# A change to a kernel

A Trainium2 kernel in raw Bass. Each change is traced through the code before it is run; then its result is given, and at the end why.

## The inputs

From the reference program:

~~~python
D_MODEL = 1024
BATCH = 1
SEQ = 512
DEPTH = 2
DEC_BATCH = 8
DEC_SEQ = 16
PAST_LEN = 512
CHUNK = 64
Q_BLOCK = 128
ROPE_THETA = 10000.0
N_DIFF_HEADS = 8
DIFF_HEAD_DIM = 64
N_SWA_HEADS = 16
N_SWA_KV_HEADS = 2
SWA_GROUP = N_SWA_HEADS // N_SWA_KV_HEADS
SWA_HEAD_DIM = 64
SWA_WINDOW = 128
SWA_BAND = SWA_WINDOW // CHUNK
D_FF = 4 * D_MODEL
DIFF_Q = N_DIFF_HEADS * 2 * DIFF_HEAD_DIM
DIFF_K = N_DIFF_HEADS * 2 * DIFF_HEAD_DIM
DIFF_V = N_DIFF_HEADS * 2 * DIFF_HEAD_DIM
SWA_Q = N_SWA_HEADS * SWA_HEAD_DIM
SWA_KV = N_SWA_KV_HEADS * SWA_HEAD_DIM
SPLIT_POINTS = (DIFF_Q, DIFF_Q + DIFF_K, DIFF_Q + DIFF_K + DIFF_V,
                DIFF_Q + DIFF_K + DIFF_V + SWA_Q,
                DIFF_Q + DIFF_K + DIFF_V + SWA_Q + SWA_KV,
                DIFF_Q + DIFF_K + DIFF_V + SWA_Q + 2 * SWA_KV,
                DIFF_Q + DIFF_K + DIFF_V + SWA_Q + 2 * SWA_KV + D_MODEL)
D_IN = DIFF_Q + DIFF_K + DIFF_V + SWA_Q + 2 * SWA_KV + 2 * D_MODEL
LN_EPS = 1e-5
def setup_inputs(seed: int = 0) -> dict:
    key = jax.random.key(seed)
    ks = jax.random.split(key, 24)
    def nrm(k, shape, scale):
        return jax.random.normal(k, shape, jnp.float32) * scale
    return {
        'x_prompt': nrm(ks[0], (BATCH, SEQ, D_MODEL), 1.0),
        'x_sample': nrm(ks[1], (DEC_BATCH, DEC_SEQ, D_MODEL), 1.0),
        'cache_diff_k': nrm(ks[2], (DEPTH, DEC_BATCH, PAST_LEN, N_DIFF_HEADS, 2, DIFF_HEAD_DIM), 1.0),
        'cache_diff_v': nrm(ks[3], (DEPTH, DEC_BATCH, PAST_LEN, N_DIFF_HEADS, 2 * DIFF_HEAD_DIM), 1.0),
        'cache_swa_k': nrm(ks[4], (DEPTH, DEC_BATCH, SWA_WINDOW, N_SWA_KV_HEADS, SWA_HEAD_DIM), 1.0),
        'cache_swa_v': nrm(ks[5], (DEPTH, DEC_BATCH, SWA_WINDOW, N_SWA_KV_HEADS, SWA_HEAD_DIM), 1.0),
        'w_in': nrm(ks[6], (DEPTH, D_MODEL, D_IN), D_MODEL ** -0.5),
        'diff_lambda_q1': nrm(ks[7], (DEPTH, DIFF_HEAD_DIM), 0.1),
        'diff_lambda_k1': nrm(ks[8], (DEPTH, DIFF_HEAD_DIM), 0.1),
        'diff_lambda_q2': nrm(ks[9], (DEPTH, DIFF_HEAD_DIM), 0.1),
        'diff_lambda_k2': nrm(ks[10], (DEPTH, DIFF_HEAD_DIM), 0.1),
        'diff_subln_g': 1.0 + nrm(ks[11], (DEPTH, 2 * DIFF_HEAD_DIM), 0.02),
        'swa_sinks': nrm(ks[12], (DEPTH, N_SWA_HEADS), 0.5),
        'w_branch_a': nrm(ks[13], (DEPTH, DIFF_V, D_MODEL), DIFF_V ** -0.5),
        'w_branch_b': nrm(ks[14], (DEPTH, SWA_Q, D_MODEL), SWA_Q ** -0.5),
        'w_o': nrm(ks[15], (DEPTH, D_MODEL, D_MODEL), BETA * D_MODEL ** -0.5),
        'ln1_g': 1.0 + nrm(ks[16], (DEPTH, D_MODEL), 0.02),
        'ln1_b': nrm(ks[17], (DEPTH, D_MODEL), 0.02),
        'w_up': nrm(ks[18], (DEPTH, D_MODEL, D_FF), D_MODEL ** -0.5),
        'w_down': nrm(ks[19], (DEPTH, D_FF, D_MODEL), BETA * D_FF ** -0.5),
        'ln2_g': 1.0 + nrm(ks[20], (DEPTH, D_MODEL), 0.02),
        'ln2_b': nrm(ks[21], (DEPTH, D_MODEL), 0.02),
    }
def setup_inputs(seed=0):
    import zlib
    import numpy as np
    out = dict(_drawn_inputs(seed))
    spreads = {}
    factors = {'diff_lambda_q1': 2.87,
     'diff_lambda_k1': 24.814,
     'diff_lambda_q2': 8.0,
     'diff_lambda_k2': 5.448,
     'diff_subln_g': 8.0,
     'swa_sinks': 27.413}
    for name, (base, spread) in spreads.items():
        noise = np.random.default_rng([zlib.crc32(name.encode()), seed]).standard_normal(out[name].shape)
        drawn = base * np.exp(spread * noise) if base else spread * noise
        out[name] = __import__('jax').numpy.asarray(drawn.astype(out[name].dtype))
    for name, factor in factors.items():
        out[name] = (out[name] * factor).astype(out[name].dtype)
    return out
~~~

## The kernel

This version passes the check below. Parts that the changes do not touch are left out, as marked.

~~~python
from contextlib import ExitStack
import concourse.bass as bass
from concourse import mybir
F32 = mybir.dt.float32
F32R = mybir.dt.float32r
BF16 = mybir.dt.bfloat16
ALU = mybir.AluOpType
ACT = mybir.ActivationFunctionType
AX_X = mybir.AxisListType.X
P = 128
D = 1024
KT = D // P
SEQ = 512
DEC_B = 8
DEC_T = 16
ROWS = SEQ + DEC_B * DEC_T
RT = ROWS // P
DEPTH = 2
CHUNK = 64
PAST = 512
HEADS = 8
DH = 64
PAIRS = 8
HALF = ROWS // 2
# ... lines 25 to 31 stand in the diff
    return {0: PLAIN_PAIRS, BRANCH_B: PLAIN_B}.get(part, 0)
PAIR_ORDER = [(part, u) for part in (GATES, BRANCH, BRANCH_B, 0, 1, 2, 3)
              for u in range(first_pair(part), FF_PAIRS)]
LAYER_PAIRS = len(PAIR_ORDER)
LAYER_SUMMED = 3 * FF_PAIRS - PLAIN_B
UP_ORDER = [(part, u) for part in range(FF_PARTS) for u in range(first_pair(part), FF_PAIRS)]
LAYER_UPS = len(UP_ORDER)
BLOCK_PARTS = (1, 2)
PAIR_RING, BLOCK_RING = 4, 16
LAYER_RING = PAIR_RING * LAYER_UPS + BLOCK_RING * len(BLOCK_PARTS)
RING_SLOTS = 4
TAKES = 9
JOB_TRANSFERS = 8
SUMS_GATES, SUMS_A, SUMS_B, SUMS_FF = range(4)
KH = KT // 2
ALPHA = (2 * DEPTH) ** 0.25
EPS = 1e-5
QK_SCALE = DH ** -0.5
NEG = -1e30
V_CHUNKS, GATE_CHUNKS, HEAD_CHUNKS, BRANCH_CHUNKS, O_CHUNKS = 8, 8, 2 * HEADS, KT + 4, 8
EARLY_CHUNKS = 6
SWA_CHUNKS = 2 + PAIRS
FF_CHUNKS = 2 * PLAIN_PAIRS + 2 * 8
AT_HEAD_0 = 0
AT_V = AT_HEAD_0 + 2
AT_GATES = AT_V + V_CHUNKS
AT_HEADS = AT_GATES + GATE_CHUNKS - 2
AT_EARLY = AT_HEADS + HEAD_CHUNKS
AT_BRANCH_A = AT_EARLY + EARLY_CHUNKS
AT_SWA = AT_BRANCH_A + KT - 2
AT_BRANCH_B = AT_SWA + SWA_CHUNKS
AT_O = AT_BRANCH_B + BRANCH_CHUNKS
AT_FF = AT_O + O_CHUNKS
CHUNKS = AT_FF + FF_CHUNKS
RAW_SLOTS = 4
AT_RING = AT_FF + 2 * PLAIN_PAIRS
FIRST_RING = PAIR_RING * (FF_PAIRS - PLAIN_PAIRS)
LAYER_RAW = CHUNKS + LAYER_RING
ROPES = 2 * HEADS + 1 + PAIRS
WINDOW_ITEMS = (0, 1, 2, 3, 4, 5, "samples 0", 6, 7, "samples 1")
PRODUCT_OF = (1, 1, 2, 2, 3, 3, 4, 5, 5, 6)
PROBS_TAKEN = (0, 0, 1, 1, 2, 2, 3, 3, 4, 5)
PRODUCTS = PRODUCT_OF[-1]
ITEMS = len(WINDOW_ITEMS)
UNIT_FIRST = (3 * P, P, P, 0)
ROW_STEPS = RT + 1
X0_PIECES = KT + 1
WARM_UP = 8
GROUPS = 2 + 2 + 2 * 2
def raw_order():
    out = []
    for l in range(DEPTH):
        out += [("chunk", l * CHUNKS + c) for c in range(AT_RING)]
        out += [("ring", l * LAYER_RING + g) for g in range(FIRST_RING)]
        out += [("chunk", l * CHUNKS + c) for c in range(AT_RING, AT_RING + 8)]
        out += [("ring", l * LAYER_RING + g) for g in range(FIRST_RING, LAYER_RING)]
        out += [("chunk", l * CHUNKS + c) for c in range(AT_RING + 8, CHUNKS)]
    return out
def ring_pair(l, part, u):
    return l * LAYER_RING + PAIR_RING * UP_ORDER.index((part, u)) + BLOCK_RING * max(0, part - 1)
# ... lines 92 to 127 left out
def build(nc, x_rows, x_cols, k_cache, v_cache, swa_kc, swa_vc, swa_k_keep, swa_v_keep, weights, cols,
# ... lines 129 to 132 left out
    with ctx:
# ... lines 134 to 169 left out
        LAST_ROWS, NEXT = (2, 3, 0, 4), (5, 6)
        DOWN_FIRST = 7
        RING = (8, 7, 0, 1)
# ... lines 173 to 285 left out
        for o, slot, cols_of in ((4, 0, slice(0, BANK)), (5, 1, slice(0, BANK)), (6, 1, slice(BANK, D))):
            for his, los in ((part_hi, part_lo), (part_hi_b, part_lo_b)):
                his[o], los[o] = w_hi[slot][:, cols_of], w_lo[slot][:, cols_of]
# ... lines 289 to 341 left out
        chunk_done = [sem(f"chunk_done{s}") for s in range(2)]
# ... lines 343 to 416 left out
        def nth(l, at_chunk, i=0):
            return l * (CHUNKS // 2) + (at_chunk // 2 + i)
# ... lines 419 to 454 left out
        def down_at(l, part):
            return nth(l, AT_FF) + (PLAIN_PAIRS if part == 0 else PLAIN_PAIRS + 4)
# ... lines 457 to 627 left out
        def _(pe):
            mm = nc.tensor.matmul
            def feature_tile(s, n, hi, lo, which, part=None, between=None, slot=None, order=None):
                slot = s if slot is None else slot
# ... lines 632 to 635 left out
                for half, k in order:
# ... lines 637 to 640 left out
                    wh, wl = w_hi[slot][:, k * P:(k + 1) * P], w_lo[slot][:, k * P:(k + 1) * P]
# ... lines 642 to 644 left out
                    if k == KT - 1:
                        last.then_inc((chunk_half_done if half == 0 else chunk_done)[s], 1)
# ... lines 647 to 652 left out
            def combined_pair(q, n, sums=None, blocks=None, t_hi=t_hi, t_lo=t_lo, first_waits=None,
# ... lines 654 to 694 left out
                product(X2, 4, (t_hi[3], t_lo[3]), False).then_inc(chunk_done[0], 1)
# ... lines 696 to 700 left out
                product(X5, 6, (t_hi[4], t_lo[4]), False).then_inc(chunk_done[1], 1)
            def up_pair(l, part, u, sums=None, waits=None, renew=None):
# ... lines 703 to 707 left out
                def product(x, o, moving, first):
                    slot, c = RING[(g + o // 2) % RING_SLOTS], o % 2 * BANK
                    for k in range(KH):
                        wh, wl = [w[slot][:, c + k * P:c + (k + 1) * P] for w in (w_hi, w_lo)]
# ... lines 712 to 743 left out
            def block_down(l, part):
# ... lines 745 to 755 left out
                def operand(o, outs, start, ready):
                    for u in range(FF_PAIRS):
                        slot, c = RING[(g + 2 * o + u // 2) % RING_SLOTS], u % 2 * BANK
# ... lines 759 to 761 left out
                        wh, wl = [w[slot][:, c:c + BANK] for w in (w_hi, w_lo)]
# ... lines 763 to 794 left out
            def row_group(n, group, hi, lo, before_k=None, between=None, before_bank=None, banks=ROW_BANKS,
# ... lines 796 to 802 left out
                for k, r in steps:
# ... lines 804 to 809 left out
                    slot = LAST_ROWS[k // 2] if between is not None else s
                    if first_slot is not None and k < 2:
                        slot = first_slot
                    if between and (r, k) in between:
                        between[r, k]()
                    wh = w_hi[slot][:, k2 * BANK:(k2 + 1) * BANK]
                    wl = w_lo[slot][:, k2 * BANK:(k2 + 1) * BANK]
# ... lines 817 to 825 left out
                    if r == RT - 1:
                        last.then_inc((chunk_half_done if k2 == 0 else chunk_done)[s], 1)
# ... lines 828 to 1095 left out
            def first_tiles(l, which, n):
                group = l * GROUPS + 4 if which else l * GROUPS
                for half in range(2):
# ... lines 1099 to 1102 left out
                    feature_tile(0, n, xt_hi, xt_lo, 0, half, slot=NEXT[0],
# ... lines 1104 to 1108 left out
                    feature_tile(1, n, xt_hi, xt_lo, 1, half, slot=NEXT[1],
                                 between={(0, 4): lambda: x_transposes(l, which, 4, 0),
                                          (0, 6): lambda: x_transposes(l, which, 4, 1)})
            def first_products():
                for k in range(KT):
                    pe.wait_ge(x_lo_ready, k + (2 if k else 1))
                    for s in range(2):
# ... lines 1116 to 1120 left out
                        for half in range(2):
# ... lines 1122 to 1127 left out
                            if k == KT - 1:
                                last.then_inc((chunk_half_done if half == 0 else chunk_done)[s], 1)
# ... lines 1130 to 1133 left out
            for l in range(DEPTH):
# ... lines 1135 to 1220 left out
                        pe.wait_ge(c11_taken, q + 1)
                        pe.wait_ge(c21_taken, q + 1)
                for v in range(2):
                    row_group(nth(l, AT_O) + 2 * v, l * GROUPS + 2 + v, act_a[0], act_a[1],
                              lambda k: pe.wait_ge(mix_ready, l * KT + k + 1),
                              three_transposes(l, 1) if v else None, None if v else o_banks_free)
                def banks_free(part, r):
                    q = pair_number(l, part, FF_PAIRS - 1)
                    if r == 3:
                        pe.wait_ge(up_taken, 2 * q + 1)
                    elif r == RT - 1:
                        pe.wait_ge(up_taken, 2 * q + 2)
                first_tiles(l, 1, nth(l, AT_FF))
                for part in range(FF_PARTS):
                    if part == 0:
                        for u in range(1, PLAIN_PAIRS):
                            for s in range(2):
                                pe.wait_ge(relu_done[s], l * PLAIN_PAIRS + u)
                                feature_tile(s, nth(l, AT_FF) + u, xt_hi, xt_lo, s)
                    for u in range(first_pair(part), FF_PAIRS):
                        if part == 0 and u == PLAIN_PAIRS:
                            waits = {s: lambda s=s: pe.wait_ge(relu_done[s], (l + 1) * PLAIN_PAIRS) for s in range(2)}
                            up_pair(l, part, u, sums_before(l, SUMS_FF), waits,
                                    lambda: pe.wait_ge(x_lo_ready, tiles_before(l, 1) + ROW_STEPS))
                        elif u == 0 and part - 1 in BLOCK_PARTS:
                            d = block_at(l, part - 1)
                            up_pair(l, part, u, None, {0: lambda: pe.wait_ge(d_taken, TAKES * d + 4),
                                                       1: lambda: pe.wait_ge(d_taken, TAKES * d + 6)})
                        else:
                            up_pair(l, part, u)
                    def down(v, between=None):
                        row_group(down_at(l, part) + 2 * v, down_group(l, part) + v, act_a[0], act_a[1],
                                  lambda k: pe.wait_ge(h_ready, l * 32 + 8 * part + (k | 1) + 1), between,
                                  (lambda r: banks_free(part, r)) if v == 0 else None,
                                  first_slot=DOWN_FIRST if v == 0 else None)
                    if part in BLOCK_PARTS:
                        block_down(l, part)
                    elif part < FF_PARTS - 1:
                        for v in range(0, 2):
                            down(v)
                    else:
                        down(0)
                        down(1, three_transposes(l + 1, 0) if l < DEPTH - 1 else {})
        @block.scalar
        def _(act):
            fn = nc.scalar.activation
            def high(s, n, slot=None, skipped=0):
                j, loads = raw_of(s, n)
                act.wait_ge(raw_loaded[j], 16 * loads)
                if slot is None:
                    if skipped < 1 or n > skipped:
                        act.wait_ge(chunk_done[s], n - skipped)
                    slot = s
                fn(w_hi[slot][:], raw[:, j, :], ACT.Copy).then_inc(w_hi_made[s], 1)
            def ring_high(g):
                j, loads = raw_of_ring(g)
                act.wait_ge(raw_loaded[j], 16 * loads)
                if g >= RING_SLOTS:
                    act.wait_ge(ring_done, g - RING_SLOTS + 1)
                l, i = divmod(g, LAYER_RING)
                slot, c = i % RING_SLOTS, slice(0, ring_cols(g))
                if i == 0:
                    act.wait_ge(ln_rows, ROW_STEPS * (l + 1))
                if i < RING_SLOTS:
                    act.wait_ge(chunk_done[slot // 3], nth(l, AT_FF) + (1 if slot < 2 else 2))
                elif FIRST_RING < i < FIRST_RING + RING_SLOTS:
                    act.wait_ge(chunk_done[slot // 3], down_at(l, 0) + (1 if slot == 1 else 4))
                fn(w_hi[RING[slot]][:, c], raw[:, j, c], ACT.Copy).then_inc(ring_hi, 1)
            def down_high(l, part, s):
                g, n = ring_pair(l, part, FF_PAIRS - 1), down_at(l, part)
                act.wait_ge(ring_done, g + (2, 4)[s])
                high(s, n, (DOWN_FIRST, 1)[s])
            def last_groups_high(n, more):
                high(0, n + 1)
                high(0, n + 2, LAST_ROWS[0])
                high(1, n + 1)
                high(1, n + 2, LAST_ROWS[1])
                high(0, n + 3, skipped=1)
                high(1, n + 3, LAST_ROWS[3])
                if more:
                    for s in range(2):
                        high(s, n + 4, NEXT[s])
            def group_high(n):
                for s, i in ((0, 1), (1, 1), (0, 2), (1, 2)):
                    high(s, n + i)
            def swap_half(l, u, s, n, scale, half):
                act.wait_ge((chunk_half_done, chunk_done)[half][s], n + 1)
                act.wait_ge(rope_added, u)
                for a in range(0, P, DH):
                    for dst, src in ((a, a + DH // 2), (a + DH // 2, a)):
                        last = fn(rope_s[dst:dst + 32, half * HALF:(half + 1) * HALF],
                                  PS[src:src + 32, bank_of(0, half), 0:HALF], ACT.Copy, scale=scale)
                last.then_inc(rope_swapped, 1)
            def swap(l, u, s, n, scale, which=0):
                act.wait_ge(chunk_done[s], n + 1)
                act.wait_ge(rope_added, u)
                for a in range(0, P, DH):
                    for dst, src in ((a, a + DH // 2), (a + DH // 2, a)):
                        last = fn(halves(rope_s[dst:dst + 32, :]), pair(which)[src:src + 32], ACT.Copy,
                                  scale=scale)
                last.then_inc(rope_swapped, 2)
            def x_high(l, which, r):
                for step, (first, end) in zip(row_steps(r), row_parts(r)):
                    act.wait_ge(ln_t_ready, tiles_before(l, which) - X0_PIECES + step)
                    fn(xt_hi[:, first:end, r * P:(r + 1) * P], transposed_tile(r)[:, first:end], ACT.Copy)\
                        .then_inc(x_hi_ready, 1)
            def head_swap(l, h, is_k, half):
                swap_half(l, l * ROPES + 2 * h + is_k, is_k, nth(l, AT_HEADS) + h, 1.0 if is_k else QK_SCALE,
                          half)
            def pair_swap(l, j, half):
                swap_half(l, l * ROPES + (2 * HEADS + 1) + j, j % 2, nth(l, AT_SWA, 1 + j // 2), QK_SCALE, half)
            def load_keys(l, h, g):
                half = DEC_B // 2 * PAST
                act.dma_start(kc[:, 4 * g:4 * g + 4, :].rearrange("p b k -> p (b k)"),
                              k_cache[l, h, :, g * half:(g + 1) * half]).then_inc(kc_loaded[g], 16)
            def load_cache(kind, l, h):
                if kind == 0:
                    for g in range(2):
                        load_keys(l, h, g)
                else:
                    act.dma_start(vc[:].rearrange("p t n -> p (t n)"), v_cache[l, h]).then_inc(vc_loaded, 16)
            def unit_exps(l, h, i):
                n, w = 4 * (l * HEADS + h) + i, (i + 1) * P
                act.wait_ge(unit_max, n + (2 if i == 0 else 1))
                act.wait_ge(unit_probs, 4 * (l * HEADS + h) + max(0, i - 1))
                first = UNIT_FIRST[i]
                for m in range(2):
                    last = fn(u_p[i % 2][:, m, 0:w], PS[:, (m if i < 2 else 2 + m), first:first + w], ACT.Exp,
# ... lines 1349 to 1395 left out
            def gate_copy(l, f):
                s, i = gate_chunk(f)
                act.wait_ge(chunk_done[s], nth(l, AT_EARLY, i) + 1)
# ... lines 1399 to 1482 left out
            def before_branch_a(l):
# ... lines 1484 to 1497 left out
                act.wait_ge(chunk_done[1], nth(l, AT_EARLY, 2) + 1)
# ... lines 1499 to 1567 left out
            def gate_b_copy(l, f):
                s, i = gate_b_chunk(f)
                act.wait_ge(chunk_done[s], nth(l, AT_BRANCH_B, i) + 1)
# ... lines 1571 to 1600 left out
            def gates_b(l):
                for f in range(4):
# ... lines 1603 to 1605 left out
                    else:
                        s, i = gate_b_chunk(f)
                        act.wait_ge(chunk_done[s], nth(l, AT_BRANCH_B, i) + 1)
# ... lines 1609 to 1668 left out
            def tb_high(l, t):
                if t == 1:
                    act.wait_ge(chunk_done[1], nth(l, AT_BRANCH_B, 1) + 1)
# ... lines 1672 to 1698 left out
            def t_high(l, which, t):
                act.wait_ge(t_ready, sums_before(l, SUMS_FF if which else SUMS_GATES) + t)
                fn(t_hi[t][:], t_full[t][:], ACT.Copy).then_inc(t_hi_ready, 1)
# ... lines 1702 to 1704 left out
            def part_highs(l, part, u, products):
# ... lines 1706 to 1708 left out
                for o in products:
# ... lines 1710 to 1716 left out
                    elif o == 4:
                        act.wait_ge(chunk_done[0], n)
                    elif o == 6 or (o == 5 and u == first):
                        act.wait_ge(chunk_done[1], n)
                    elif u == first:
                        if last_up:
                            act.wait_ge(chunk_done[0], last_up)
# ... lines 1724 to 1732 left out
            def up_seed(l, part, u, i):
# ... lines 1734 to 1747 left out
                else:
                    act.wait_ge(chunk_done[0], n + 1)
# ... lines 1750 to 1763 left out
            def ff_seed(l, part, u, i):
                q, g = pair_number(l, part, u), ring_pair(l, part, u)
                act.wait_ge(up_done, 3 * q + i + 1)
                if i < 2:
                    if part == 0 and u == PLAIN_PAIRS:
# ... lines 1769 to 1802 left out
            def gate_half(l, u, odd, part=GATES):
# ... lines 1804 to 1807 left out
                if odd:
                    act.wait_ge(chunk_done[1], n + 1)
# ... lines 1810 to 1861 left out
            def up_tile(l, u, s):
                t = l * 2 * PLAIN_PAIRS + 2 * u + s
                tile = tmp2 if s else tmp1
                act.wait_ge(chunk_done[s], nth(l, AT_FF) + u + 1)
                if u:
                    act.wait_ge(h_ready, l * 32 + 2 * u + s - 1)
                fn(halves(tile[:]), pair(s), ACT.Relu).then_inc(relu_done[s], 1)
                if u + 1 < PLAIN_PAIRS:
                    high(s, nth(l, AT_FF, 1) + u)
                act.wait_ge(relu_done[s], l * PLAIN_PAIRS + u + 1)
                fn(act_a[0][:, 2 * u + s, :], tile[:], ACT.Square).then_inc(h_hi_ready, 1)
                act.wait_ge(h_hi_ready, t + 1)
                fn(tile[:], tile[:], ACT.Square).then_inc(sq_done, 1)
# ... lines 1875 to 1885 left out
            def next_high(l, part, u, i):
                if u < FF_PAIRS - 1 or part in BLOCK_PARTS:
                    ring_high(ring_pair(l, part, u) + PAIR_RING + i)
                elif i in (1, 3):
                    down_high(l, part, i // 2)
            def up_pair(l, part, u):
                last = u == FF_PAIRS - 1
                first = u == first_pair(part)
                begun = (part, u) == (0, PLAIN_PAIRS)
# ... lines 1895 to 1937 left out
            def block_down(l, part):
                g = ring_block(l, part)
                def highs(first, end):
                    for c in range(first, end):
                        ring_high(g + c)
# ... lines 1943 to 1982 left out
                act.wait_ge(raw_loaded[s], 16)
                first_high(s, KH, KT)
            for t in range(KH, KT):
                first_x_high(t)
            for l in range(DEPTH):
                if l:
                    act.wait_ge(input_rows, l * ROW_STEPS)
                    act.dma_start(x_all[l - 1].rearrange("(r p) d -> p r d", p=P), rows[:]).then_inc(y_stored, 16)
                for s in range(2):
                    high(s, nth(l, AT_V), skipped=1)
                if l == 0:
                    act.wait_ge(small_loaded, 16 * SMALL_LOADS)
                    act.wait_ge(lam_link, 2)
                    fn(lam2, lam2, ACT.Exp).then_inc(lam_exp, 1)
                for is_k in range(2):
                    swap(l, l * ROPES + is_k, is_k, nth(l, AT_HEAD_0),
                         1.0 if is_k else QK_SCALE, is_k)
                group_high(nth(l, AT_V))
                t_high(l, 0, 1)
                high(0, nth(l, AT_V, 3))
                t_high(l, 0, 2)
                t_high(l, 0, 3)
                high(1, nth(l, AT_V, 3))
                t_high(l, 0, 4)
                part_highs(l, GATES, 0, range(7))
                for u in range(FF_PAIRS):
                    gate_pair(l, u)
                act.preload_act_table_set("natural_log_exp_and_others")
                all_heads(act, l, head)
                last_head_end(l)
                before_branch_a(l)
                for u in range(FF_PAIRS):
                    branch_pair(l, u)
                act.preload_act_table_set("natural_log_exp_and_others")
                act.dma_start(s_k[:, :, :, 0:64].rearrange("p a b k -> p (a b) k"),
                              swa_kc[l].rearrange("p (a k) -> p a k", k=64)).then_inc(swa_cache_loaded, 16)
                act.dma_start(s_v[0:64].rearrange("p t n -> p (t n)"), swa_vc[l]).then_inc(swa_cache_loaded, 16)
                for kv in range(2):
                    for half in range(2):
                        d = slice(half * DH, (half + 1) * DH)
                        last = fn(sk_dup[d, kv, :], sk_t[kv * DH:(kv + 1) * DH, 0:SEQ], ACT.Copy)
                last.then_inc(swa_k_dup, 1)
                act.wait_ge(branch_taken, l * 16 + 8)
                act.dma_start(mix_a[:], a_t[:]).then_inc(mix_moved, 16)
                pair_swap(l, 0, 0)
                pair_swap(l, 0, 1)
                high(0, nth(l, AT_SWA, 2))
                act.wait_ge(swa_vt_ready, l + 1)
                fn(sv_rows[:].rearrange("p t n -> p (t n)"), flat[:, 0:7 * P], ACT.Copy)
                for x in range(2):
                    fn(s_v[DH:P, 4 * x:4 * x + 4, :],
                       flat[DH:P, (7 + x) * P:(8 + x) * P].unsqueeze(1).to_broadcast([DH, 4, P]), ACT.Copy)\
                        .then_inc(swa_v_ready, 1)
                pair_swap(l, 1, 0)
                pair_swap(l, 1, 1)
                window_attention(l)
                gates_b(l)
                act.preload_act_table_set("natural_log_exp_and_others")
                act.wait_ge(mix_ready, KT * (l + 1))
                load_norm(l, 0)
# ... lines 2043 to 2057 stand in the diff
                ff_fifth(l, 0, PLAIN_PAIRS)
                ring_high(g + 3)
                ff_seed(l, 0, PLAIN_PAIRS, 1)
                for part in range(FF_PARTS):
                    for u in range(first_pair(part), FF_PAIRS):
                        up_pair(l, part, u)
                    if part in BLOCK_PARTS:
                        block_down(l, part)
                    elif part < FF_PARTS - 1:
                        group_high(down_at(l, part))
                        for s in range(2):
                            high(s, down_at(l, part) + 3)
                        for i in range(PAIR_RING):
                            ring_high(ring_pair(l, part + 1, 0) + i)
                    else:
                        act.wait_ge(ring_done, ring_pair(l, part, FF_PAIRS - 1) + 1)
                        act.wait_ge(up_taken, 2 * (pair_number(l, part, FF_PAIRS - 1) + 1))
                        load_norm(l, 1)
                        last_groups_high(down_at(l, part), l < DEPTH - 1)
                normalise(l, 1)
            act.wait_ge(v_stored, 16 * DEPTH)
            act.wait_ge(swa_stored, 32 * DEPTH)
            for p in range(2):
                act.wait_ge(k_stored[p], 16 * DEPTH * HEADS // 2)
        @block.vector
        def _(dve):
            v = nc.vector
            def rotate(l, u, s, n, scale, adds, before_adds=None, which=0):
                dve.wait_ge(rope_added, u)
                dve.wait_ge(chunk_done[s], n + 1)
                dve.wait_ge(rope_swapped, 2 * u + 2)
                v.scalar_tensor_tensor(halves(rope_c[:]), pair(which), scale, halves(cos[:]),
                                       ALU.mult, ALU.mult).then_inc(rope_cos_done, 2)
                v.tensor_tensor(rope_s[:], rope_s[:], sin[:], ALU.mult).then_inc(rope_sin_done, 2)
                if before_adds:
                    before_adds()
                add_parts(u, adds)
            def turn(u, s, n, scale, half):
                if half == 0:
                    dve.wait_ge(rope_added, u)
                dve.wait_ge((chunk_half_done, chunk_done)[half][s], n + 1)
                dve.wait_ge(rope_swapped, 2 * u + half + 1)
                c = slice(half * HALF, (half + 1) * HALF)
                v.scalar_tensor_tensor(rope_c[:, c], PS[:, bank_of(0, half), 0:HALF], scale, cos[:, c],
                                       ALU.mult, ALU.mult).then_inc(rope_cos_done, 1)
                v.tensor_tensor(rope_s[:, c], rope_s[:, c], sin[:, c], ALU.mult).then_inc(rope_sin_done, 1)
            def add_parts(u, adds):
                dve.wait_ge(rope_cos_done, 2 * u + 2)
                dve.wait_ge(rope_sin_done, 2 * u + 2)
                for out, parts, cols_of in adds:
                    last = v.tensor_tensor(out, cols_of(rope_c[parts]), cols_of(rope_s[parts]), ALU.add)
                last.then_inc(rope_added, 1)
            LOW, HIGH = slice(0, DH), slice(DH, P)
            def low(s, n, slot=None):
                slot = s if slot is None else slot
                dve.wait_ge(w_hi_made[s], n + 1)
                v.tensor_tensor(w_lo[slot][:], raw[:, raw_of(s, n)[0], :], w_hi[slot][:].bitcast(F32), ALU.subtract)\
                    .then_inc(w_ready[s], 1)
            def ring_low(g):
                slot, c = RING[g % RING_SLOTS], slice(0, ring_cols(g))
                dve.wait_ge(ring_hi, g + 1)
                v.tensor_tensor(w_lo[slot][:, c], raw[:, raw_of_ring(g)[0], c], w_hi[slot][:, c].bitcast(F32),
                                ALU.subtract).then_inc(ring_ready, 1)
# ... lines 2121 to 2202 left out
            def head(l, h, p, first, more, uses):
# ... lines 2204 to 2236 left out
                low(0, nth(l, AT_HEADS, 2) + h)
# ... lines 2238 to 2247 left out
                low(1, nth(l, AT_HEADS, 2) + h)
            def last_head_end(l):
# ... lines 2250 to 2259 left out
                low(0, nth(l, AT_EARLY, 2))
# ... lines 2261 to 2264 left out
                low(1, nth(l, AT_EARLY, 2))
# ... lines 2266 to 2301 left out
            def branch_pair(l, u):
# ... lines 2303 to 2311 left out
                if last:
                    low(0, nth(l, AT_SWA, 1))
# ... lines 2314 to 2327 left out
                if last:
                    taken(l, u, 1)
                    low(1, nth(l, AT_SWA, 1))
# ... lines 2331 to 2371 left out
            def window_attention(l):
                for i in range(ITEMS):
# ... lines 2374 to 2379 left out
                    low(s, nth(l, AT_SWA, at_chunk))
# ... lines 2381 to 2397 left out
            def branch_b(l):
                s, i = gate_b_chunk(3)
                low(s, nth(l, AT_BRANCH_B, i + 1))
                b_sum(l, 1)
                plain_b(l, 0)
                low(0, nth(l, AT_BRANCH_B, 3))
# ... lines 2404 to 2406 left out
                low(1, nth(l, AT_BRANCH_B, 3))
# ... lines 2408 to 2440 left out
                low(0, nth(l, AT_O))
# ... lines 2442 to 2448 left out
                low(1, nth(l, AT_O))
# ... lines 2450 to 2452 left out
            def plain_b(l, f):
# ... lines 2454 to 2456 left out
                dve.wait_ge(chunk_done[s], nth(l, AT_BRANCH_B, i) + 1)
# ... lines 2458 to 2482 left out
            def b_sum(l, u):
# ... lines 2484 to 2488 left out
                elif u == 2:
                    dve.wait_ge(chunk_done[1], nth(l, AT_BRANCH_B, 1) + 1)
# ... lines 2491 to 2512 left out
            def take(group, n, r, out, residual=None, banks=ROW_BANKS):
                if r < RT - 1:
                    dve.wait_ge(row_acc_ready, group * (RT - 1) + r + 1)
                else:
                    dve.wait_ge(chunk_done[1], n)
# ... lines 2518 to 2525 left out
            def take_group(group, n, half, residual=None, banks=ROW_BANKS):
                low(0, n - 1)
                low(1, n - 1)
                low(0, n)
                for r in range(RT):
                    take(group, n, r, half_rows(half)(r), residual, banks)
                low(1, n)
            def take_last_but_one(group, n, residual, more, loaded=0):
                low(0, n + 1)
                low(0, n + 2, LAST_ROWS[0])
                low(1, n + 1)
                low(1, n + 2, LAST_ROWS[1])
                low(0, n + 3)
                low(1, n + 3, LAST_ROWS[3])
                if more:
                    for s in range(2):
                        low(s, n + 4, NEXT[s])
# ... lines 2543 to 2595 left out
            def x_sums(l, which, u):
                before = sums_before(l, SUMS_FF if which else SUMS_GATES)
                hi, lo = [[[quarter(t[:].bitcast(F32), k, r) for r in range(2)] for k in range(2)]
                          for t in (xt_hi, xt_lo)]
                full = [None] + [t_full[t][:] for t in range(1, 5)]
                b12, b22 = b12_full[:], b22_full[:]
                step = 12 * l + 8 * which
                if u == 1:
                    if l or which:
                        dve.wait_ge(x_lo_ready, tiles_before(l, which) + ROW_STEPS)
                    else:
                        dve.wait_ge(x_lo_ready, KT + 1)
                    if not which:
                        for s in range(2):
                            dve.wait_ge(chunk_done[s], nth(l, AT_HEAD_0) + 1)
                    v.tensor_tensor(b12, hi[0][1], lo[0][1], ALU.add).then_inc(t_step, 1)
                    dve.wait_ge(t_step, step + 1)
                    v.tensor_tensor(full[1], b12, hi[0][0], ALU.subtract).then_inc(t_step, 1)
                    dve.wait_ge(t_step, step + 2)
                    v.tensor_tensor(full[1], full[1], lo[0][0], ALU.subtract).then_inc(t_ready, 1)
                elif u == 2:
                    if which:
                        dve.wait_ge(chunk_done[1], nth(l, AT_FF) + 1)
                    v.tensor_tensor(b22, hi[1][1], lo[1][1], ALU.add).then_inc(t_step, 1)
                    dve.wait_ge(t_step, step + 3)
                    dve.wait_ge(t_ready, before + 1)
                    v.tensor_tensor(full[2], b22, full[1], ALU.subtract).then_inc(t_ready, 1)
                    v.tensor_tensor(full[3], b12 if which else b22, b22 if which else b12, ALU.subtract)\
                        .then_inc(t_ready, 1)
                elif u == 3:
                    dve.wait_ge(t_ready, before + 2)
                    v.tensor_tensor(full[4], hi[1][0], full[2], ALU.subtract).then_inc(t_step, 1)
                    dve.wait_ge(t_step, step + 4)
                    v.tensor_tensor(full[4], full[4], lo[1][0], ALU.add).then_inc(t_ready, 1)
            def x_sum_low(l, which, t):
                before = sums_before(l, SUMS_FF if which else SUMS_GATES)
                dve.wait_ge(t_hi_ready, before + t)
                dve.wait_ge(t_ready, before + (2, 4, 3, 4)[t - 1])
                v.tensor_tensor(t_lo[t][:], t_full[t][:], t_hi[t][:].bitcast(F32), ALU.subtract)\
                    .then_inc(t_lo_ready, 1)
# ... lines 2636 to 2672 left out
            def up_add(l, part, u, odd):
# ... lines 2674 to 2681 left out
                if odd:
                    dve.wait_ge(chunk_done[0], n + 1)
# ... lines 2684 to 2749 left out
            def block_down(l, part):
                g = ring_block(l, part)
                def lows(first, end):
                    for c in range(first, end):
                        ring_low(g + c)
# ... lines 2755 to 2785 left out
            def gate_pair(l, u):
# ... lines 2787 to 2794 left out
                if last:
                    low(0, nth(l, AT_HEADS, 1))
# ... lines 2797 to 2809 left out
                else:
                    low(1, nth(l, AT_HEADS, 1))
            def next_low(l, part, u, i):
                if u < FF_PAIRS - 1 or part in BLOCK_PARTS:
                    ring_low(ring_pair(l, part, u) + PAIR_RING + i)
                elif i in (1, 3):
                    low(i // 2, down_at(l, part), (DOWN_FIRST, 1)[i // 2])
# ... lines 2817 to 2894 left out
            for l in range(DEPTH):
                v.memset(z_all[:], 0.0).then_inc(z_zeroed, 1)
                for s in range(2):
                    low(s, nth(l, AT_V))
# ... lines 2899 to 2907 left out
                for s in range(2):
                    low(s, n + 1)
                x_sums(l, 0, 1)
                low(0, n + 2)
                for r in range(RT):
                    take(l * GROUPS, n + 2, r, half_rows(0)(r), None, V_BANKS)
                low(1, n + 2)
                x_sums(l, 0, 2)
                x_sum_low(l, 0, 1)
                low(0, n + 3)
                x_sums(l, 0, 3)
                low(1, n + 3)
                x_sum_low(l, 0, 2)
                x_sum_low(l, 0, 3)
                if l:
                    dve.wait_ge(input_rows, l * ROW_STEPS)
                first_pair_weights(l, GATES)
                x_sum_low(l, 0, 4)
                for r in range(RT):
                    take(l * GROUPS + 1, n + 4, r, half_rows(1)(r), None, V_BANKS)
                part_low(l, GATES, 0, 5)
                part_low(l, GATES, 0, 6)
                for u in range(FF_PAIRS):
                    gate_pair(l, u)
                all_heads(dve, l, head)
                last_head_end(l)
                dve.wait_ge(unit_pv, 3 * HEADS * (l + 1))
                dve.wait_ge(dec_ms_ready, HEADS * (l + 1))
                weight_sums(l, BRANCH, 0, 1)
                weight_sums(l, BRANCH, 0, 3)
                a_sum_low(l, 2)
                part_low(l, BRANCH, 0, 0)
                weight_sums(l, BRANCH, 0, 2)
                part_low(l, BRANCH, 0, 1)
                dve.wait_ge(gate_stored, 16 * 8 * (l + 1))
                rotate(l, l * ROPES + 2 * HEADS, 0, nth(l, AT_EARLY, 2), 1.0,
                       [(sk_t[:], slice(0, P), lambda t: t[:])])
                for o in (2, 3):
                    part_low(l, BRANCH, 0, o)
                weight_sums(l, BRANCH, 0, 4)
                a_sum_low(l, 3)
                part_low(l, BRANCH, 0, 4)
                a_sum_low(l, 4)
                part_low(l, BRANCH, 0, 5)
                part_low(l, BRANCH, 0, 6)
                for u in range(FF_PAIRS):
                    branch_pair(l, u)
                pair_turn(l, 0, 0)
                pair_turn(l, 0, 1)
                pair_adds(l, 0)
                low(0, nth(l, AT_SWA, 2))
                pair_turn(l, 1, 0)
                window_max(l, 0)
                pair_turn(l, 1, 1)
                pair_adds(l, 1)
                window_attention(l)
                branch_b(l)
                take_last_but_one(l * GROUPS + 2, nth(l, AT_O), ALPHA, True, l + 1)
                take_and_normalise(l, 0, l * GROUPS + 3, nth(l, AT_O) + 2, ALPHA)
                def up_tile_low(u, s):
                    t = 2 * u + s
                    dve.wait_ge(sq_done, l * 2 * PLAIN_PAIRS + t + 1)
                    v.tensor_tensor(act_a[1][:, t, :], (tmp2 if s else tmp1)[:], act_a[0][:, t, :].bitcast(F32),
# ... lines 2971 to 2992 stand in the diff
                    for u in range(first_pair(part), FF_PAIRS):
                        up_pair(l, part, u)
                    if part in BLOCK_PARTS:
                        block_down(l, part)
                    elif part < FF_PARTS - 1:
                        take_group(group, n + 2, 0, ALPHA)
                        for s in range(2):
                            low(s, n + 3)
                        for i in range(PAIR_RING - 1):
                            ring_low(ring_pair(l, part + 1, 0) + i)
                        for r in range(RT):
                            take(group + 1, n + 4, r, half_rows(1)(r), ALPHA)
                        ring_low(ring_pair(l, part + 1, 0) + PAIR_RING - 1)
                    else:
                        wait_apart(dve, d_taken, TAKES * len(BLOCK_PARTS) * (l + 1))
                        take_last_but_one(group, n, 1.0, l < DEPTH - 1)
                        take_and_normalise(l, 1, group + 1, n + 2, 1.0)
def stream(w_in, w_a, w_b, w_o, w_up, w_down):
    import numpy as np
    def feature_tiles(w, tiles):
        t = w.reshape(KT, P, -1, P).transpose(2, 1, 0, 3).reshape(-1, P, D)
        return [t[f] for f in tiles]
    def row_form(w):
        t = w.reshape(KT // 2, 2, P, 2, BANK).transpose(3, 0, 2, 1, 4).reshape(-1, P, D)
        return list(t)
    out = []
    for l in range(DEPTH):
        q, k, v = (w_in[l][:, i * D:(i + 1) * D] for i in range(3))
        rest = w_in[l][:, 3 * D:]
        sq, sk, sv = rest[:, 0:D], rest[:, D:D + P], rest[:, D + P:D + 2 * P]
        ga, gb = rest[:, D + 2 * P:2 * D + 2 * P], rest[:, 2 * D + 2 * P:]
        for h in range(HEADS):
            out += feature_tiles(q, [h]) + feature_tiles(k, [h])
            if h == 0:
                out += row_form(v)
                out += feature_tiles(ga, range(4, KT)) + feature_tiles(gb, range(4, KT))
        out += feature_tiles(ga, range(KH)) + feature_tiles(sk, [0]) + feature_tiles(sv, [0])
        out += feature_tiles(w_a[l], range(KT)) + feature_tiles(sq, range(PAIRS))
        out += feature_tiles(gb, range(4))
        out += feature_tiles(w_b[l], range(KT))
        out += row_form(w_o[l])
        out += feature_tiles(w_up[l], range(2 * PLAIN_PAIRS))
        for part in range(FF_PARTS):
            if part not in BLOCK_PARTS:
                out += row_form(w_down[l][part * D:(part + 1) * D])
    return np.ascontiguousarray(np.stack(out))
def blocks(w_up, w_down):
    import numpy as np
    up = w_up.reshape(DEPTH, 2, KH, P, FF_PARTS * FF_PAIRS, 2, P).transpose(0, 5, 1, 4, 3, 2, 6)
    up = up.reshape(DEPTH, 4, FF_PARTS * FF_PAIRS, P, BANK)
    tiles = [part * FF_PAIRS + u for part, u in UP_ORDER]
    first, count = BLOCK_PARTS[0], len(BLOCK_PARTS)
    down = w_down[:, first * D:(first + count) * D].reshape(DEPTH, count, 2, 2, 2, P, 2, BANK)
    down = down.transpose(0, 1, 4, 6, 2, 5, 3, 7).reshape(DEPTH, count, 4, 2, P, D)
    return np.ascontiguousarray(up[:, :, tiles]), np.ascontiguousarray(down)
def tables():
    import math
    import numpy as np
    half = DH // 2
    inv = (np.float32(10000.0) ** (-np.arange(half, dtype=np.float32) / np.float32(half))).astype(np.float32)
# ... lines 3053 to 3153 left out
~~~

## The check

Each version is built for the chip and then run in the instruction-level simulator with its race detector on. The run must end, and the outputs must be finite and agree with the reference within bounds. A version can fail by a data race, a semaphore race, a deadlock, NaN or inf, wrong values, a read of memory that it has not written, or a refusal by the build. The simulator fills memory that was never written with NaN and refuses most reads of bytes that still belong to an earlier tile.

## Change 1, to the kernel above

~~~diff
--- before.py
+++ after.py
@@ -25,7 +25,7 @@
 BANK = 512
 FF_PARTS = 4
 FF_PAIRS = KT // 2
-PLAIN_PAIRS = 2
+PLAIN_PAIRS = 1
 PLAIN_B = 2
 GATES, BRANCH, BRANCH_B = FF_PARTS, FF_PARTS + 1, FF_PARTS + 2
 def first_pair(part):
@@ -2043,15 +2043,13 @@
                 last_groups_high(nth(l, AT_O), True)
                 normalise(l, 0)
                 g = ring_pair(l, 0, PLAIN_PAIRS)
+                ring_high(g)
                 up_tile(l, 0, 0)
                 t_high(l, 1, 1)
                 up_tile(l, 0, 1)
-                ring_high(g)
                 t_high(l, 1, 2)
+                ring_high(g + 1)
                 t_high(l, 1, 3)
-                up_tile(l, 1, 0)
-                ring_high(g + 1)
-                up_tile(l, 1, 1)
                 ff_seed(l, 0, PLAIN_PAIRS, 0)
                 ring_high(g + 2)
                 t_high(l, 1, 4)
@@ -2971,22 +2969,18 @@
                                     ALU.subtract).then_inc(h_ready, 1)
                 g = ring_pair(l, 0, PLAIN_PAIRS)
                 x_sums(l, 1, 1)
-                low(0, nth(l, AT_FF, 1))
+                ring_low(g)
+                x_sum_low(l, 1, 1)
                 up_tile_low(0, 0)
                 x_sums(l, 1, 2)
-                low(1, nth(l, AT_FF, 1))
                 up_tile_low(0, 1)
-                ring_low(g)
-                x_sum_low(l, 1, 1)
+                ring_low(g + 1)
+                x_sum_low(l, 1, 2)
                 x_sums(l, 1, 3)
-                x_sum_low(l, 1, 2)
-                ring_low(g + 1)
                 x_sum_low(l, 1, 3)
-                up_tile_low(1, 0)
                 ring_low(g + 2)
                 x_sum_low(l, 1, 4)
                 ring_low(g + 3)
-                up_tile_low(1, 1)
                 wait_apart(dve, ln_rows, ROW_STEPS * (l + 1))
                 for part in range(FF_PARTS):
                     group, n = down_group(l, part), down_at(l, part)
~~~

### Trace

1. Hunks in order.
 - `PLAIN_PAIRS` goes from 2 to 1. It alters `first_pair(0)`, `UP_ORDER`, `LAYER_UPS`, `LAYER_RING`, `FF_CHUNKS`, `CHUNKS`, `AT_RING`, `FIRST_RING`, `down_at`, `relu_done` targets, and the PE loop `range(1, PLAIN_PAIRS)`.
 - ScalarE: `ring_high(g)` moves ahead of `up_tile(l, 0, 0)`, `ring_high(g + 1)` moves between `t_high` 2 and 3, and `up_tile(l, 1, ·)` is removed. Touched: raw slots, `w_hi[8]`, `w_hi[7]`, `ring_hi`, `chunk_done`.
 - VectorE: `low(s, nth(l, AT_FF, 1))` and `up_tile_low(1, ·)` are removed, `x_sum_low(l, 1, 1)` moves ahead of `x_sums(l, 1, 2)`, and `x_sum_low(l, 1, 2)` moves ahead of `x_sums(l, 1, 3)`. Touched: `t_lo`, `t_ready`, `t_hi_ready`, `w_ready`, `ring_ready`.

2. Constants. `UP_ORDER` now has 3+4+4+4 = 15 pairs, so `LAYER_RING` = 60+32 = 92, a multiple of 4. `g % 4` therefore still equals `i % 4` in both layers. `FF_CHUNKS` = 2+16 = 18, matching `feature_tiles(w_up[l], range(2))` plus 8 chunks each for parts 0 and 3. `FIRST_RING` = 12, which is three pairs of four. The host stream and the chunk entries of `raw_order` agree in length.

3. Removed plain pair. `up_tile` no longer reaches `if u + 1 < PLAIN_PAIRS: high(...)`, since 1 < 1 is false. The matching `low` calls are gone too, so `w_hi_made` and `w_ready` skip nothing: the next chunk is `down_at(l, 0)` = nth(l, AT_FF)+1, consecutive. The PE loop is empty. This part balances.

4. Does `ring_high(g)` at its new place hang? i = 0, so it needs `ln_rows` at `ROW_STEPS * (l + 1)` and `chunk_done[0]` at nth(l, AT_FF)+1. The second comes from `first_tiles` through `feature_tile(0, ...)`. The `ln_rows` increments are in left-out lines; the old order waited for them ahead of the second plain pair, so no fault is asserted here.

5. Does the moved `x_sum_low(l, 1, 1)` find its count? Let before = `sums_before(l, SUMS_FF)`. `x_sums(l, 1, 1)` ends with one `.then_inc(t_ready, 1)`, on `full[1]`, giving before+1. `x_sum_low` with t = 1 executes `dve.wait_ge(t_ready, before + (2, 4, 3, 4)[t - 1])`, which is before+2. Increments two and three are in `x_sums(l, 1, 2)`, on `full[2]` and `full[3]`. The new DVE order is `x_sums(l, 1, 1)`, `ring_low(g)`, `x_sum_low(l, 1, 1)`, `up_tile_low(0, 0)`, `x_sums(l, 1, 2)`.
 The increment that would release the wait is thus issued behind it on the same engine. VectorE is strict FIFO, and the wait blocks its stream.

6. Could another engine supply `t_ready`? The `t_full` sums shown for this set come from DVE `x_sums`. ScalarE's `t_high(l, 1, t)` waits for before+t before reading `t_full[t]`, so before+2 has to mean that `full[2]` exists. That consumer fixes the numbering: the next unit belongs to `x_sums(l, 1, 2)`. The old order had that call ahead of `x_sum_low(l, 1, 1)`, and the gates phase does likewise (`x_sums(l, 0, 2)`, then `x_sum_low(l, 0, 1)`). DVE stops in layer 0.

7. The same question for `x_sum_low(l, 1, 2)`: it needs before+4. After `x_sums(l, 1, 2)` the count is before+3, and the fourth is `full[4]` in `x_sums(l, 1, 3)`, now later on DVE. A second self-wait.

8. `ring_high(g + 2)`: i = 2, slot = 2, so the wait is `chunk_done[slot // 3]` = `chunk_done[0]` at nth(l, AT_FF)+2. Formerly the plain pair u = 1 gave that second count. Now `first_tiles` gives nth+1, and the next is the first down chunk, number nth+1, in `row_group(down_at(l, part) ...)`. PE issues it only after all `up_pair` calls of part 0, whose operands include ring chunk g+2. That chunk needs this very `ring_high`. Chunk g+3 (slot 3, `chunk_done[1]`) has the same form. The body of PE `up_pair` is partly left out, but its slots come from `RING[(g + o // 2) % RING_SLOTS]`, which covers g+2. This cycle would hold even without step 5.

9. Remaining places. `FIRST_RING < i < FIRST_RING + RING_SLOTS` now covers i = 13 to 15, the first pair of part 1 apart from its first chunk, as before. `w_hi[8]` is written after the first tiles are done, and those read slots 5 and 6. No access that runs ahead of the stop shows an open race in the printed lines.

10. Weighing. The DVE self-wait on `t_ready` is met first and holds on every schedule. ScalarE then blocks on `t_high(l, 1, 2)`, which needs before+2. Behind it stands the independent `chunk_done` cycle. Nothing printed points to an earlier refusal or race. The forecast is a deadlock in layer 0's feed-forward entry.

Verdict before the run: it deadlocks (chance of passing: 2 in 100).

### Result

The version deadlocked.

~~~text
DeadlockException: Deadlock detected!
simulate(): machine quiescent with 9 timeline(s) still parked — deadlock:
  Core 0: DVE waits for an instruction of its own.
  Core 0: DVE is stuck at I-23944 (TensorTensor, kernel.py:2632): t_ready (Sem223) is 13 and must be >= 14. DVE I-23951 (TensorTensor, kernel.py:2620) would add 1, but comes 4 instructions after this wait, on the same engine; 18 more instructions would add to it.
  Core 0: SP is stuck at I-392 (DMACopy, kernel.py:547): ring_ready (Sem244) is 1 and must be >= 2. DVE I-23956 (TensorTensor, kernel.py:2117) would add 1, but comes 7 instructions after I-23944, where DVE is stuck; 182 more instructions would add to it.
  Core 0: PL is stuck at I-1151 (DMACopy, kernel.py:581): w_ready0 (Sem106) is 38 and must be >= 39. DVE I-24019 (TensorTensor, kernel.py:2112) would add 1, but comes 41 instructions after I-23944, where DVE is stuck; 53 more instructions would add to it.
  Core 0: ACT is stuck at I-18377 (Activation, kernel.py:1701): t_ready (Sem223) is 13 and must be >= 14. DVE I-23951 (TensorTensor, kernel.py:2620) would add 1, but comes 4 instructions after I-23944, where DVE is stuck; 18 more instructions would add to it.
  Core 0: PE is stuck at I-6462 (EventSemaphore, just before kernel.py:712): t_lo_ready (Sem225) is 12 and must be >= 13. DVE I-23944 (TensorTensor, kernel
~~~

## Trying a fix

Steps 5 and 6 found it: `t_ready` at 13 is before+1, DVE needs 14, and I-23951 stands behind it. Steps 7 and 8 name what waits behind. `x_sum_low` must follow its sums; slots 2 and 3 must count `PLAIN_PAIRS` tiles. The message is cut at PE.

~~~diff
--- before.py
+++ after.py
@@ -1283,5 +1283,5 @@
                     act.wait_ge(ln_rows, ROW_STEPS * (l + 1))
                 if i < RING_SLOTS:
-                    act.wait_ge(chunk_done[slot // 3], nth(l, AT_FF) + (1 if slot < 2 else 2))
+                    act.wait_ge(chunk_done[slot // 3], nth(l, AT_FF) + (1 if slot < 2 else PLAIN_PAIRS))
                 elif FIRST_RING < i < FIRST_RING + RING_SLOTS:
                     act.wait_ge(chunk_done[slot // 3], down_at(l, 0) + (1 if slot == 1 else 4))
@@ -2971,11 +2971,11 @@
                 x_sums(l, 1, 1)
                 ring_low(g)
-                x_sum_low(l, 1, 1)
                 up_tile_low(0, 0)
                 x_sums(l, 1, 2)
                 up_tile_low(0, 1)
+                x_sum_low(l, 1, 1)
+                x_sums(l, 1, 3)
+                x_sum_low(l, 1, 2)
                 ring_low(g + 1)
-                x_sum_low(l, 1, 2)
-                x_sums(l, 1, 3)
                 x_sum_low(l, 1, 3)
                 ring_low(g + 2)
~~~

Before+2 and before+4 are now issued ahead of their waits. For slots 2 and 3 the awaited count comes from `first_tiles`, which reads slots 5 and 6 and follows the last O group on PE, so `w_hi[0]` and `w_hi[1]` are free. The relative order of sums and lows is that of the passing kernel. The risk is a left-out wait or raw-slot rule tied to two plain pairs, hidden so far. A pass is likelier than not. Chance of passing: 77 in 100.

The patched version passed the check.

The run confirms that both waits on `t_ready` are met and that no later deadlock or race follows; the patched version was not run on a chip. The patch cures the fault. It gives up the change's early places for `x_sum_low(l, 1, 1)` and `x_sum_low(l, 1, 2)`, and puts `ring_low(g + 1)` behind the latter. `PLAIN_PAIRS` stays 1 and `ring_low(g)` stays early. No run tested the `ring_high` hunk alone.

## Why change 1 failed

The deciding rule comes from the code and the message: a wait cannot be met by an increment behind it in the same stream. In the kernel before the change, `x_sums(l, 1, 2)` stood ahead of `x_sum_low(l, 1, 1)`, and `x_sums(l, 1, 3)` ahead of `x_sum_low(l, 1, 2)`. The Trainium skill's page "TensorE: Matmul & The Clock Gate" gives VectorE's queue as strict FIFO, so a chip would hang too (not run).

The trace in hindsight. The forecast was right, and step 5 decided it. Step 7's second self-wait was never reached; the patched version does not have it, since `x_sums(l, 1, 3)` now precedes `x_sum_low(l, 1, 2)`. Step 8's `chunk_done` cycle is not in the patched version either, which waits for nth(l, AT_FF)+1; that it deadlocks alone is likely but not run, as PE's `up_pair` is partly left out. Step 4 left the `ln_rows` wait open on unprinted lines; the failing run got past it, since ACT is parked at a `t_high` that stands behind `ring_high(g)`, and the patched version, which keeps that place, passed. Step 9 goes too far where it has `w_hi[8]` written after the first tiles are done: for slot 0, `ring_high` waits on `chunk_done[0]`, which the first of the two tiles raises, so the second may still be running. That tile reads slot 6, so this opens no race.

To carry over. When calls on one engine are reordered, work out each moved wait's target count, and check that the increments it needs from the same engine stand earlier in that stream and that those from other engines do not depend on work behind the wait. When a loop count shrinks, recheck the hard-coded completion counts that the removed trip used to supply.
